# A change to a kernel

A Trainium2 kernel in raw Bass. Each change is traced through the code before it is run; then its result is given, and at the end why.

## The inputs

From the reference program:

~~~python
D_MODEL = 1024
BATCH = 1
SEQ = 256
DEPTH = 2
HEAD_DIM = 64
A_HEADS = 8
A_KV_HEADS = 2
B_GROUPS = ((128, 1), (512, 4), (2048, 16))
B_HEADS_PER_GROUP = 4
B_HEADS = len(B_GROUPS) * B_HEADS_PER_GROUP
GRID_W = 64
ROPE_THETA = 10000.0
Q_BLOCK = 128
N_EXPERTS = 16
N_GROUPS = 4
EXPERTS_PER_GROUP = N_EXPERTS // N_GROUPS
TOP_K = 2
D_EXPERT = 256
LN_EPS = 1e-5
RMS_EPS = 1e-6
DN_ALPHA = (2.0 * DEPTH) ** 0.25
DN_BETA = (8.0 * DEPTH) ** -0.25
A_Q = A_HEADS * HEAD_DIM
A_KV = A_KV_HEADS * HEAD_DIM
B_W = B_HEADS * HEAD_DIM
B_OUT = B_HEADS_PER_GROUP * HEAD_DIM
N_IN = A_Q + 2 * A_KV + 3 * B_W + 2 * D_MODEL
IN_SPLITS = (A_Q, A_Q + A_KV, A_Q + 2 * A_KV, A_Q + 2 * A_KV + B_W,
             A_Q + 2 * A_KV + 2 * B_W, A_Q + 2 * A_KV + 3 * B_W)
CHUNK = 64
N_A_LAYERS = max(1, DEPTH // 2)
N_B_LAYERS = DEPTH - N_A_LAYERS
GLA_HEADS = 4
GLA_DK = D_MODEL // 2 // GLA_HEADS
GLA_DV = D_MODEL // GLA_HEADS
GLA_GATE_RANK = 16
GLA_GATE_TAU = 16.0
DIFF_HEADS = 8
def setup_inputs(seed=0):
    out = dict(first_inputs(seed))
    for name, value in second_inputs(seed + 1).items():
        if name != "x":
            out[name + "_2"] = value
    return out
def setup_inputs(seed=0):
    import zlib
    import numpy as np
    out = dict(_drawn_inputs(seed))
    spreads = {}
    factors = {'b_ada': 3.032,
     'q_norm_g': 8.0,
     'k_norm_g': 8.0,
     'a_b_gate_2': 4.058,
     'a_g_norm_2': 7.878,
     'b_lam_k1_2': 2.88,
     'b_lam_q2_2': 64.0,
     'b_lam_k2_2': 200.0,
     'b_g_sub_2': 22.014,
     'moe_b_group_2': 7.162,
     'moe_b_router_2': 8.0}
    for name, (base, spread) in spreads.items():
        noise = np.random.default_rng([zlib.crc32(name.encode()), seed]).standard_normal(out[name].shape)
        drawn = base * np.exp(spread * noise) if base else spread * noise
        out[name] = jnp.asarray(drawn.astype(out[name].dtype))
    for name, factor in factors.items():
        out[name] = (out[name] * factor).astype(out[name].dtype)
    return out
~~~

## The kernel

This version passes the check below. Parts that the changes do not touch are left out, as marked.

~~~python
import math
from contextlib import ExitStack
import numpy as np
import concourse.bass as bass
from concourse import mybir
F32 = mybir.dt.float32
F32R = mybir.dt.float32r
BF16 = mybir.dt.bfloat16
I32 = mybir.dt.int32
ALU = mybir.AluOpType
ACT = mybir.ActivationFunctionType
AX = mybir.AxisListType.X
P = 128
T = 256
TT = T // P
D = 1024
KD = D // P
DEPTH = 2
# ... lines 19 to 23 left out
NE = 16
F_1, F_2 = 256, 512
CHUNK = 64
GH, GDK, GDV = 4, 128, 256
LR = 16
DH = 8
DDV = 128
# ... lines 31 to 38 left out
W = 512
SLOT = 4096
RING = 4
ADA_SLOTS = 6 * D // W
IN_SLOTS = 6
GATE_SLOTS = 4
CAP = P // 2
PAIRS = NE // 2
# ... lines 47 to 49 left out
ADA_IN_MIXER = [[(0, n) for n in range(4, 10)] + [(1, n) for n in range(4)] + [(0, 10), (0, 11)],
                [(1, n) for n in range(4, ADA_SLOTS)]]
# ... lines 52 to 54 left out
ATTENTION_SLOTS = [
    (("ada", 0), ("gate", 0), ("ada", 1), ("gate", 1), ("ada", 2), ("gate", 2), ("ada", 3), ("gate", 3), ("ada", 4)),
    (("ada", 0), ("gate", 0), ("ada", 1), ("gate", 1), ("ada", 2), ("gate", 2), ("gate", 3))]
ADA_AT_STEP = [3, 1]
# ... lines 59 to 64 stand in the diff
    [("ada_first", len(ADA_FIRST))]
# ... lines 66 to 70 left out
    SLOTS[_name] = N_SLOTS
    N_SLOTS += _n
CONST = {}
N_CONST = 0
for _name, _n in (("ident", P), ("eps_ln", 1), ("eps_rms", 1), ("one", 1), ("cos", TT * 32), ("sin", TT * 32),
                  ("later", P), ("before", P), ("place", CAP), ("in_chunk", 2), ("visible", 3 * P),
                  ("behind", 16), ("fold", 32), ("bucket", W), ("dist0", TT * T), ("dist1", T), ("dist2", T),
                  ("spare", W)):
# ... lines 79 to 82 left out
for _name, _n in (("qn0", HD), ("qn1", HD), ("kn0", HD), ("kn1", HD), ("router_bias", NE),
                  ("lq1", HD), ("lk1", HD), ("lq2", HD), ("lk2", HD), ("b_group0", 4),
                  ("b_router0", NE), ("b_group1", 4), ("b_router1", NE)):
# ... lines 86 to 90 left out
for _name, _n in (("c", KD), ("router", KD * 32), *((f"mix{l}", 2 * KD) for l in range(DEPTH)),
# ... lines 92 to 94 left out
    N_COLS += _n
# ... lines 96 to 102 stand in the diff
    return SLOTS[f"in{l}"] + b + sum(x < b for x in ADA_BEHIND_IN[l])
# ... lines 104 to 106 left out
def ada_index(l, i):
    return len(ADA_BEHIND_IN[l]) + i
# ... lines 109 to 112 left out
MOE_NAMES = ("moe0", "moe1", "moe2", "moe3")
def pair_slots(fc):
    return fc + fc // 2
# ... lines 116 to 118 left out
    def made(self, sem):
        self.own[sem.name] = self.own.get(sem.name, 0) + 1
        return self.own[sem.name]
    def seen(self, sem, n=1):
        self.others[sem.name] = self.others.get(sem.name, 0) + n
        return self.others[sem.name]
# ... lines 125 to 127 left out
    def take(self):
        self.j += 1
        return self.j - 1
def nth(j):
# ... lines 132 to 138 stand in the diff
BANKS = RING + len(OPEN)
def ring_order():
    banks, rounds, last = [], [], [-RING + b for b in range(RING)] + [None] * len(OPEN)
# ... lines 142 to 150 left out
        last[b] = s
# ... lines 152 to 156 left out
    for first, end in OPEN.get(b, ()):
# ... lines 158 to 164 left out
def build(nc, x, consts, vecs, cols, rows, ln_vecs, stream, rel_rows, out):
    with ExitStack() as ctx:
        def sb(name, n, parts=P):
            return ctx.enter_context(nc.sbuf_tensor(name, [parts, n], F32))
        def sb_twin(name, n, parts=P):
            at = -(-nc.sbuf_base // 32) * 32
            return sb(name, n, parts), nc.alloc_sbuf_tensor_at(f"{name}_r", [parts, n], F32R, offset=at)
        def sem(name):
            return ctx.enter_context(nc.semaphore(name))
# ... lines 174 to 176 left out
        cst, cst_r = sb_twin("cst", N_CONST + 2 * D)
        vec, col = sb("vec", N_VECS - N_EARLY_VECS), sb("col", N_COLS - N_EARLY_COLS)
        gain_sb = cst[:, N_CONST:N_CONST + 2 * D]
        early, early_r = sb_twin("early", SLOT)
# ... lines 181 to 183 left out
        ada_lo = early_r[:, N_ROWS:N_ROWS + 2 * W]
        ada_hi = cst_r[:, CONST["spare"][0]:CONST["spare"][0] + W]
# ... lines 186 to 188 left out
        ones_r = ctx.enter_context(nc.sbuf_tensor("ones", [P, P], F32R))
        ones = ones_r[:, :].bitcast(F32)
# ... lines 191 to 197 stand in the diff
        CHOSEN = chosen_h[:, :].rearrange("p (t n) -> p t n", t=TT)
        overflow = ctx.enter_context(nc.sbuf_tensor("overflow", [P, 1], I32))
        neg_max, exp_sum, share = sb("neg_max", 8), sb("exp_sum", 8), sb("share", 8)
        lam = sb("lam", 8)
        route_w = sb("route_w", KD * 32)
        row_sums = sb("row_sums", 8 * 32)
# ... lines 204 to 206 left out
        area, area_r = sb_twin("area", 18432)
# ... lines 208 to 210 left out
        ring.append(early[:, :])
# ... lines 212 to 217 stand in the diff
            return cst[:, o:o + n]
# ... lines 219 to 223 left out
        def column(name, a=KD):
            o, n = COLS[name]
            return col_at(o, n).rearrange("p (a b) -> p a b", a=a)
# ... lines 227 to 229 left out
        def rows_(name, parts):
            o, n = ROWS[name]
            return row[0:parts, o:o + n]
# ... lines 233 to 238 stand in the diff
        def cut(o, a, b):
# ... lines 240 to 255 left out
        SEL = ht_r[:, :].rearrange("p (t n) -> p t n", t=TT)
        SEL_F = ht_r[:, :].bitcast(F32).rearrange("p (t n) -> p t n", t=TT)
        BACK = mt_r[:, :].rearrange("p (a t) -> p a t", a=PAIRS)
        X_HI = area_r[:, 0:2048].rearrange("p (t n) -> p t n", t=TT)
        X_LO = xn_r[:, :].rearrange("p (t n) -> p t n", t=TT)
# ... lines 261 to 266 left out
        ALL_DOWN, ALL_SILU, ALL_ACT = xn_sb[:, 0:1024], xn_sb[:, 1024:1280], xn_sb[:, 1280:1536]
        GK, GV, GR = cut(0, TT, W), cut(1024, TT, D), cut(3072, TT, D)
# ... lines 269 to 275 stand in the diff
        SB2 = [area[:, 6144 + 1024 * i:6144 + 1024 * (i + 1)] for i in range(2)]
# ... lines 277 to 284 left out
        work = [ctx.enter_context(nc.psum_tensor(f"work{i}", [P, W], F32)) for i in range(4)]
        acc = [ctx.enter_context(nc.psum_tensor(f"acc{i}", [P, W], F32)) for i in range(4)]
        LATE_BANKS = [acc[0], work[3]]
        FIRST_BANKS = [work[1:3], [acc[3], work[3]]]
        slot_loaded = [sem(f"slot_loaded{i}") for i in range(BANKS)]
        slot_used = [sem(f"slot_used{i}") for i in range(BANKS)]
        bank_filled = [sem(f"bank_filled{i}") for i in range(4)]
        bank_drained = [sem(f"bank_drained{i}") for i in range(4)]
        acc_filled, acc_drained = sem("acc_filled"), sem("acc_drained")
        first_loaded, inputs_loaded, tables_loaded, consts_set = (
# ... lines 295 to 301 stand in the diff
        scores_ready, scores_taken, flip_ready, pt_by_dve, pt_by_act = (
            sem(n) for n in ("scores_ready", "scores_taken", "flip_ready", "pt_by_dve", "pt_by_act"))
# ... lines 304 to 309 left out
        logit_ready, comb_ready = sem("logit_ready"), sem("comb_ready")
# ... lines 311 to 319 stand in the diff
            sem(n) for n in ("sel_ready", "gathered", "xg_by_act", "xg_by_dve"))
# ... lines 321 to 324 left out
        half_summed, y_hi_ready, y_lo_ready = (
# ... lines 326 to 332 stand in the diff
        kv_ready, o_ready, o_taken, gla_ready, gla_flipped, gla_mt_ready = (
# ... lines 334 to 340 left out
        N_FIRST, N_INPUTS = 3, 1
# ... lines 342 to 345 left out
        def slot_free(s):
            if s in FREED_BY_JOB:
                return FREED_BY_JOB[s]
            b = RING_BANK[s]
            return slot_used[b], sum(RING_BANK[q] == b and q not in FREED_BY_JOB for q in range(s + 1))
        @block.gpsimd
        def _(pool):
# ... lines 353 to 355 left out
            def load_ln(n):
                if n:
                    pool.wait_ge(ln_used, n)
                pool.dma_start(LNV, bass.AP(ln_vecs.tensor, n * 2 * D, [[0, P], [D, 2], [1, D]]))\
# ... lines 360 to 368 stand in the diff
                .then_inc(tables_loaded, 16)
# ... lines 370 to 372 left out
            def ada(l, i):
# ... lines 374 to 380 left out
                for half in (SLOT // 2, SLOT // 4):
                    pool.wait_ge(pool_chain, n_chain[0] + 1)
                    n_chain[0] += 1
                    pool.tensor_tensor(w[:, 0:half], w[:, 0:half], w[:, half:2 * half], ALU.add).then_inc(pool_chain, 1)
# ... lines 385 to 393 stand in the diff
                pool.tensor_tensor(X_LO[:, 0, :], XN[:, 0, :], X_HI[:, 0, :], ALU.subtract).then_inc(x_lo_ready, 1)
            pool.wait_ge(act_chain, 1)
# ... lines 396 to 409 left out
        def _(pe):
# ... lines 411 to 416 left out
            def part_transposed(k):
                if transposed_jobs and k % 2 == 0:
                    pe.wait_ge(*transposed_jobs.pop(0))
# ... lines 420 to 432 left out
            def flipped(dst, src, w, c0, last=None, ks=KD, k0=0, n=P):
                for k in range(ks):
                    part_transposed(k)
                    ins = pe.matmul(dst, w[:, k, c0:c0 + n], src[:, k0 + k, :], start=k == 0, stop=k == ks - 1)
                if last is not None:
                    ins.then_inc(last, 1)
                return ins
# ... lines 440 to 447 left out
            def flip_tokens(t, banks=None):
                for half in range(2):
                    pe.wait_ge(xn_ready, C.seen(xn_ready))
                    bank = banks[half] if banks else acc[t + 2 * half]
                    for k in range(4):
                        c = (4 * half + k) * P
                        ins = pe.transpose(bank[:, k * P:(k + 1) * P], XN[:, t, c:c + P], ident)
                    ins.then_inc(xt_flipped, 1)
# ... lines 456 to 462 left out
            def await_tokens():
                transposed_jobs.extend((ht_by_act, C.seen(ht_by_act)) for _ in range(KD // 2))
# ... lines 465 to 526 left out
            def moe(number, fc):
# ... lines 528 to 538 left out
                pe.matmul(work[1][:, 0:NE], ones_h[:, :], CHOSEN[:, 1, :], start=False, stop=True).then_inc(counted, 1)
                if number < DEPTH:
# ... lines 541 to 553 stand in the diff
                    gather(0, kk, work[kk])
# ... lines 555 to 594 left out
# ... lines 595 to 602 stand in the diff
                    for f in range(fc):
# ... lines 604 to 724 left out
            def ada_sums(l, n, bank, filled):
# ... lines 726 to 734 stand in the diff
                    ins = pe.matmul(bank[:, :], one_hot.to_broadcast([ADA_SLOTS, P]), bias, start=False, stop=True)
# ... lines 736 to 747 left out
            def ada_after_in(l, b):
                for (layer, n), at in zip(ADA_IN_MIXER[l], ADA_SUMMED_AFTER_IN[l]):
                    if at != b:
                        continue
# ... lines 752 to 773 stand in the diff
                    await_tokens()
                    wait_acc_free()
                for b in range(IN_SLOTS):
# ... lines 777 to 811 left out
                    else:
# ... lines 813 to 819 stand in the diff
# ... lines 820 to 981 left out
# ... lines 982 to 994 stand in the diff
# ... lines 995 to 1213 left out
        def _(sp):
# ... lines 1215 to 1223 stand in the diff
                sp.wait_ge(*slot_free(max(s for s in range(SLOTS["v"]) if RING_BANK[s] == RING + 1)))
# ... lines 1225 to 1247 left out
        def _(act):
            C = Counts()
            J = Jobs()
            act.wait_ge(first_loaded, 16 * N_FIRST)
            act.activation(silu_c[:, :], col_at(0, KD), ACT.Silu).then_inc(act_chain, 1)
# ... lines 1253 to 1259 stand in the diff
                j = J.take()
                act.wait_ge(bank_filled[j % 4], nth(j))
                src = work[j % 4][parts[0]:parts[1], 0:n] if src is None else src(work[j % 4])
                act.activation(dst, src, func, scale=scale).then_inc(bank_drained[j % 4], 1)
                return j
# ... lines 1265 to 1289 left out
            def norm_root(t, norms=1):
                for _ in range(norms):
                    act.wait_ge(var_ready, C.seen(var_ready))
                    act.activation(std[:, t:t + 1], mean_var[:, 2 * t + 1:2 * t + 2], ACT.Sqrt, bias=const("eps_ln")).then_inc(std_ready, 1)
# ... lines 1294 to 1329 left out
            def moe(number, fc, func, scale, shift):
# ... lines 1331 to 1347 left out
                def pair(p):
# ... lines 1349 to 1353 left out
                        take_gathered(p // 2 + 1, p % 2 * 2, bank, 4 + 2 * p)
# ... lines 1355 to 1364 stand in the diff
                    for t in range(TT):
                        act.wait_ge(rest["steps_done"], t + 1)
# ... lines 1367 to 1440 left out
            def ada_take(s, n):
                bank, drained, _ = fill()
                a = ada_acc[:, (n % 2) * W:(n % 2 + 1) * W]
                act.activation(a[:, 0:T], bank[:, 0:T], ACT.Copy).then_inc(slot_used[RING_BANK[s]], 1)
                act.activation(a[:, T:W], bank[:, T:W], ACT.Copy).then_inc(drained, 1)
# ... lines 1446 to 1457 stand in the diff
            ada_finish(*ADA_FIRST[2])
# ... lines 1459 to 1569 left out
# ... lines 1570 to 1576 stand in the diff
            act.activation(REL8[:, 0:1], REL8[:, 0:1], ACT.Copy).then_inc(rel_row_ready, 1)
# ... lines 1578 to 1689 left out
        def _(dve):
# ... lines 1691 to 1741 left out
            def residual_part(b, gain, order, summed=None):
# ... lines 1743 to 1748 left out
                else:
                    tmp = XN[:, t, n * W:(n + 1) * W]
                    dve.tensor_tensor(tmp, acc[b][:, :], GAIN[:, gain, n * W:(n + 1) * W], ALU.mult).then_inc(acc_drained, 1)
                    dve.wait_ge(acc_drained, C.made(acc_drained))
# ... lines 1753 to 1759 stand in the diff
                        residual_part(2 * n + t, gain, order)
                        stats(t, n)
# ... lines 1762 to 1767 stand in the diff
                        dve.wait_ge(ln_loaded, C.seen(ln_loaded, 16))
                    full_norm(t)
                    if then == "out":
                        dve.tensor_copy(scrap[:, 24 + t:25 + t], X[:, t, 0:1]).then_inc(out_ready, 1)
                        C.made(out_ready)
                    else:
                        for n in range(2):
                            stats(t, n)
                        moments(t)
                        take_root(t)
                        normalised(t)
                acc_seen[0] += 4
# ... lines 1780 to 1801 left out
            def split_rows_second():
                weighed, other = (area[:, o:o + 256].rearrange("p (k n) -> p k n", k=KD) for o in (0, 256))
                for l in range(DEPTH):
                    w, (g, b) = column(f"route{l}"), norm_columns(2 * l + 1)
                    sums = [area[:, 512 + 64 * l + 32 * i:512 + 64 * l + 32 * (i + 1)] for i in range(2)]
                    weigh(weighed, w, g)
                    weigh(other, w, b)
                    after(sum_blocks(sums[0], weighed))
                    ins = sum_blocks(sums[1], other)
                    if l:
                        ins.then_inc(rows_split, 1)
                    else:
                        after(ins)
            def rows_to_route(number, gain):
# ... lines 1816 to 1827 left out
                for t in range(TT):
# ... lines 1829 to 1863 left out
                    dve.tensor_tensor(both, drop, rstd[:, t:t + 1], ALU.mult).then_inc(tokens_scaled, 1)
                acc_seen[0] += 4
# ... lines 1866 to 1871 stand in the diff
                return route[:, i * 32:i * 32 + a * n].rearrange("p (a n) -> p a n", a=a)
# ... lines 1873 to 1893 left out
            def combine(scores, divisor):
# ... lines 1895 to 1900 left out
                if divisor is not None:
                    dve.tensor_tensor(top, top, divisor, ALU.mult).then_inc(dve_chain, 1)
# ... lines 1903 to 1909 stand in the diff
                scores = route_logit[:, 0:TT * NE].rearrange("p (t n) -> p t n", t=TT)
# ... lines 1911 to 1954 left out
            def experts(number, fc, scale, shift, before_combine, combine_now, between=()):
                rest = REST[number]
                before_pairs = PAIRS * number
# ... lines 1958 to 1965 stand in the diff
                                      place[:, :, 4 * d:4 * d + 4, None].to_broadcast([P, TT, 4, CAP]),
                                      const("place")[:, None, None, :].to_broadcast([P, TT, 4, CAP]),
                                      ALU.is_equal).then_inc(sel_ready, 1)
                def take_gathered(double, kk, bank, job):
                    dve.wait_ge(gathered, 16 * number + job + 1)
                    for k in range(2):
                        kd = 2 * kk + k
                        ins = dve.tensor_scalar(XG[double % 2][:, kd, :], bank[:, k * 4 * CAP:(k + 1) * 4 * CAP],
# ... lines 1974 to 1979 stand in the diff
# ... lines 1980 to 1988 left out
                def slot_combs(first, last, bank):
                    half = 1 if first else 0
# ... lines 1991 to 1998 stand in the diff
# ... lines 1999 to 2001 left out
                def pair(p):
# ... lines 2003 to 2011 left out
                    if p == 1:
# ... lines 2013 to 2018 stand in the diff
                    steps = 2 * fc
                    over_comb = rt(8)
                    for t in range(TT):
                        dve.tensor_tensor(XN[:, t, :], X_HI[:, t, :], X_LO[:, t, :], ALU.add).then_inc(rest["rest_ready"], 1)
                    dve.tensor_scalar(over_comb, place, CAP + 0.5, None, ALU.is_gt).then_inc(rest["product"], 1)
                    dve.wait_ge(rest["product"], 1)
                    dve.tensor_tensor(over_comb, over_comb, route_comb, ALU.mult).then_inc(rest["rest_ready"], 1)
                    dve.wait_ge(rest["comb_spread"], TT + PAIRS)
                    with dve.Fori(0, PAIRS) as i:
# ... lines 2028 to 2038 stand in the diff
# ... lines 2039 to 2045 left out
            def ada(s, n, layer=None, split=None):
# ... lines 2047 to 2053 left out
                for k in range(1, KD):
                    done = ada_ready if k == KD - 1 and split is None else dve_chain
                    dve.scalar_tensor_tensor(a, w[:, k, :], silu_c[:, k:k + 1], a, ALU.mult, ALU.add).then_inc(done, 1)
# ... lines 2057 to 2063 stand in the diff
                    dve.wait_ge(dve_chain, C.made(dve_chain))
# ... lines 2065 to 2068 left out
                    dve.tensor_tensor(ada_lo[:, (n % 2) * W:(n % 2 + 1) * W], a, ada_hi[:, :], ALU.subtract).then_inc(ada_ready, 1)
                    dve.wait_ge(ada_ready, C.made(ada_ready))
# ... lines 2071 to 2079 stand in the diff
                stats(t, 1)
                moments(t)
# ... lines 2082 to 2087 stand in the diff
                for j in js:
                    dve.wait_ge(bank_drained[j % 4], nth(j))
# ... lines 2090 to 2100 left out
                    dve.tensor_copy(before_h[:, :], const("before"))
# ... lines 2102 to 2214 left out
                split_rows_first(l)
# ... lines 2216 to 2224 stand in the diff
                dve.tensor_tensor(TMP[:, 0:HD], vector_(f"lq{i + 1}"), vector_(f"lk{i + 1}"), ALU.mult).then_inc(dve_chain, 1)
# ... lines 2226 to 2298 left out
            dve.wait_ge(gla_ready, 3)
# ... lines 2300 to 2306 stand in the diff
            for t in range(TT):
# ... lines 2308 to 2403 left out
            dve.wait_ge(half_ready, 4)
# ... lines 2405 to 2411 stand in the diff
    c = np.zeros((P, N_CONST), np.float32)
# ... lines 2413 to 2433 left out
    rel = np.arange(W - 1) - (T - 1)
# ... lines 2435 to 2457 left out
def kernel(**inputs):
# ... lines 2459 to 2467 left out
        fc = gate.shape[2] // P
# ... lines 2469 to 2514 left out
    cols = np.concatenate(
# ... lines 2516 to 2519 left out
        + [blocked(a["a_w_in_2"][0][:, 6 * W:]), a["b_g_sub_2"][0].reshape(DDV, 1), a["a_g_norm_2"][0].reshape(KD, P).T]
# ... lines 2521 to 2528 stand in the diff
        a["q_norm_g"][0], a["q_norm_g"][1], a["k_norm_g"][0], a["k_norm_g"][1], a["router_bias"],
# ... lines 2530 to 2545 left out
~~~

## The check

Each version is built for the chip and then run in the instruction-level simulator with its race detector on. The run must end, and the outputs must be finite and agree with the reference within bounds. A version can fail by a data race, a semaphore race, a deadlock, NaN or inf, wrong values, a read of memory that it has not written, or a refusal by the build. The simulator fills memory that was never written with NaN and refuses most reads of bytes that still belong to an earlier tile.

## Change 1, to the kernel above

~~~diff
--- before.py
+++ after.py
@@ -59,6 +59,7 @@
 ADA_BY_DVE = [1, 0]
 ADA_LATE = [10, 11]
 ADA_SPLIT = [4, 5]
+ADA_ROWS = [ADA_LATE[0], *range(1, ADA_LATE[0]), 0, *range(ADA_LATE[0] + 1, ADA_SLOTS)]
 SLOTS = {}
 N_SLOTS = 0
 for _name, _n in (
@@ -96,7 +97,7 @@
 N_EARLY_COLS = COLS["route0"][0]
 ROWS = {}
 N_ROWS = 0
-for _name, _n in (("ada0", W), ("ada1", W), ("gate2", W), ("b_gate", W), ("rel", DH)):
+for _name, _n in (("ada0", W), ("ada1", W), ("gate2", W), ("gate2_again", W), ("rel", DH)):
     ROWS[_name] = (N_ROWS, _n)
     N_ROWS += _n
 def in_slot(l, b):
@@ -132,7 +133,7 @@
     return j // 4 + 1
 OPEN = {RING: ((SLOTS["moe0"] + 2, SLOTS["in1"]), (SLOTS["moe1"] + 2, N_SLOTS)),
         RING + 1: ((SLOTS["moe0"] + 2, SLOTS["in1"]), (SLOTS["moe1"] + 2, SLOTS["gla_in"]),
-                   (SLOTS["moe2"] + 4, SLOTS["v"]), (SLOTS["moe3"] + 4, N_SLOTS)),
+                   (SLOTS["moe2"] + 7, SLOTS["v"]), (SLOTS["moe3"] + 7, N_SLOTS)),
         RING + 2: ((SLOTS["gla_in"] + 3, N_SLOTS),),
         RING + 3: ((0, SLOTS["ada0_0"]),),
         RING + 4: ((SLOTS["gla_out"], N_SLOTS),)}
@@ -191,7 +192,7 @@
         stat = sb("stat", TT * 12)
         mean_var = sb("mean_var", TT * 2)
         std, rstd = sb("std", 32), sb("rstd", 32)
-        route = sb("route", 24 * TT * NE)
+        route, route_r = sb_twin("route", 24 * TT * NE)
         comb_slot = sb("comb_slot", PAIRS)
         before_h, ones_h, chosen_h = (ctx.enter_context(nc.sbuf_tensor(n, [P, w], BF16))
                                       for n, w in (("before_h", P), ("ones_h", P), ("chosen_h", TT * NE)))
@@ -212,6 +213,7 @@
         def tiles(t, a):
             return t[:, :].rearrange("p (a b) -> p a b", a=a)
         X, XN, MT, HT = tiles(x_sb, TT), tiles(xn_sb, TT), tiles(mt_sb, KD), tiles(ht_sb, KD)
+        LATE_HI = cst_r[:, N_CONST + D:N_CONST + 2 * D].rearrange("p (i n) -> p i n", i=2)
         GAIN, LNV = gain_sb.rearrange("p (a b) -> p a b", a=2), tiles(ln_sb, 2)
         def const(name):
             o, n = CONST[name]
@@ -233,6 +235,7 @@
         ident = const("ident")
         ROUTE_W = route_w[:, :].rearrange("p (k n) -> p k n", k=KD)
         route_comb = route[:, 20 * 32:21 * 32].rearrange("p (t n) -> p t n", t=TT)
+        COMB_PARTS = route_r[:, 18 * 32:20 * 32].rearrange("p (t n) -> p t n", t=TT)
         route_logit = route[:, 21 * 32:22 * 32]
         ROW_TERM, LOGITS = route[:, 9 * 32:9 * 32 + 40], route[:, 9 * 32 + 40:9 * 32 + 80]
         route_exp = route[:, 22 * 32:22 * 32 + TT * 20]
@@ -269,7 +272,7 @@
         GQT = cut(5120, GH, T)
         STATE = [cut(6144 + 1024 * c, GH, GDV) for c in range(T // CHUNK)]
         LOGA = cut(10240, TT, W)
-        LRT = area[0:LR, 11264:11264 + T]
+        LRT = area[:, 11264:11264 + T]
         DECAY = area[:, 11520:11536].rearrange("p (h t c) -> p h t c", h=GH, t=TT)
         SQ = cut(12288, GH, GDV)
         QT2, KT2, V2 = cut(0, 2 * 4, T), cut(2048, 2 * 4, T), cut(4096, TT, D)
@@ -295,7 +298,7 @@
             sem(n) for n in ("first_loaded", "inputs_loaded", "tables_loaded", "consts_set"))
         act_chain, dve_chain, pool_chain = sem("act_chain"), sem("dve_chain"), sem("pool_chain")
         ln_loaded, ln_used, rows_loaded = sem("ln_loaded"), sem("ln_used"), sem("rows_loaded")
-        ada_ready, ada_used, silu_spread = (sem(n) for n in ("ada_ready", "ada_used", "silu_spread"))
+        ada_ready, ada_used = (sem(n) for n in ("ada_ready", "ada_used"))
         ada_by_pool, late_filled, late_drained = (sem(n) for n in ("ada_by_pool", "late_filled", "late_drained"))
         fill_filled = [sem(f"fill_filled{i}") for i in range(3)]
         fill_drained = [sem(f"fill_drained{i}") for i in range(3)]
@@ -311,9 +314,9 @@
         xt_flipped, ht_by_act, raw_taken = (sem(n) for n in ("xt_flipped", "ht_by_act", "raw_taken"))
         parts_summed, parts_by_act, logits_summed, logits_made, scores_made = (
             sem(n) for n in ("parts_summed", "parts_by_act", "logits_summed", "logits_made", "scores_made"))
-        rows_split, rows_ready, tokens_scaled = sem("rows_split"), sem("rows_ready"), sem("tokens_scaled")
-        counted, place_ready, counts_read = sem("counted"), sem("place_ready"), sem("counts_read")
-        exp_ready, lse_ready = sem("exp_ready"), sem("lse_ready")
+        rows_split, tokens_scaled = sem("rows_split"), sem("tokens_scaled")
+        counted, counts_read = sem("counted"), sem("counts_read")
+        exp_ready, y_scaled = sem("exp_ready"), sem("y_scaled")
         chosen_ready, overflow_ready = sem("chosen_ready"), sem("overflow_ready")
         x_hi_ready, x_lo_ready = (sem(n) for n in ("x_hi_ready", "x_lo_ready"))
         sel_ready, gathered, xg_by_act, xg_by_dve = (
@@ -326,7 +329,7 @@
             sem(n) for n in ("half_summed", "y_hi_ready", "y_lo_ready"))
         def overflow_sems(name):
             return dict((what, sem(f"{name}_{what}")) for what in (
-                "rest_ready", "steps_done", "comb_spread", "loaded", "summed", "silu", "product", "act"))
+                "rest_ready", "steps_done", "comb_spread", "loaded", "summed", "silu", "product", "act") + (("gained",) if name in MOE_NAMES[:DEPTH] else ()))
         REST = [overflow_sems(f"moe{i}") for i in range(4)]
         gate_abs, gate_log, log_decay_ready, k_decayed, state_ready = (
             sem(n) for n in ("gate_abs", "gate_log", "log_decay_ready", "k_decayed", "state_ready"))
@@ -360,9 +363,11 @@
                     .then_inc(ln_loaded, 16)
             pool.wait_ge(slot_loaded[RING_BANK[3]], 16 * nth_round(3))
             pool.dma_start(row[:, :], rows).then_inc(rows_loaded, 16)
-            for i, n in enumerate(ADA_SPLIT):
-                at = 32 * (i + 1)
+            for at, n in ((32, ADA_SPLIT[0]), (64, ADA_SPLIT[1]), (96, ADA_LATE[1])):
                 pool.dma_start(early[at:at + 1, 0:DEPTH * W], rows[n:n + 1, 0:DEPTH * W]).then_inc(rows_loaded, 16)
+            o, again = ROWS["gate2"][0], ROWS["gate2_again"][0]
+            for g in range(32, P, 32):
+                pool.dma_start(early[g:g + 32, o:o + W], rows[:, again:again + W]).then_inc(rows_loaded, 16)
             pool.wait_ge(slot_loaded[RING_BANK[5]], 16 * nth_round(5))
             pool.dma_start(vec_early, bass.AP(vecs.tensor, 0, [[0, P], [1, N_EARLY_VECS]])).then_inc(tables_loaded, 16)
             pool.dma_start(vec[:, :], bass.AP(vecs.tensor, N_EARLY_VECS, [[0, P], [1, N_VECS - N_EARLY_VECS]]))\
@@ -385,9 +390,26 @@
                 n_chain[0] += 1
                 pool.wait_ge(pool_chain, n_chain[0])
                 pool.wait_ge(ada_used, n - 1)
-                pool.tensor_tensor(a, w[:, 0:W], w[:, W:2 * W], ALU.add).then_inc(ada_by_pool, 1)
-                n_done[0] += 1
-                pool.wait_ge(ada_by_pool, n_done[0])
+                layer, piece = ADA_IN_MIXER[l][ada_index(l, i)]
+                late = piece in ADA_LATE
+                done, count = (pool_chain, n_chain) if late else (ada_by_pool, n_done)
+                pool.tensor_tensor(a, w[:, 0:W], w[:, W:2 * W], ALU.add).then_inc(done, 1)
+                count[0] += 1
+                pool.wait_ge(done, count[0])
+                if late:
+                    i = ADA_LATE.index(piece)
+                    row_at = slice(96 * i, 96 * i + 1)
+                    pool.wait_ge(rows_loaded, 16 * 7)
+                    pool.tensor_tensor(a[row_at, :], a[row_at, :], early[row_at, layer * W:(layer + 1) * W], ALU.add)\
+                        .then_inc(pool_chain, 1)
+                    n_chain[0] += 1
+                    pool.wait_ge(pool_chain, n_chain[0])
+                    pool.tensor_copy(LATE_HI[:, i, :], a).then_inc(pool_chain, 1)
+                    n_chain[0] += 1
+                    pool.wait_ge(pool_chain, n_chain[0])
+                    pool.tensor_tensor(ada_lo[:, (n % 2) * W:(n % 2 + 1) * W], a, LATE_HI[:, i, :], ALU.subtract).then_inc(ada_by_pool, 1)
+                    n_done[0] += 1
+                    pool.wait_ge(ada_by_pool, n_done[0])
                 pool.memset(scrap[:, n:n + 1], 0.0).then_inc(slot_used[RING_BANK[s]], 1)
             def low_part(number):
                 pool.wait_ge(x_hi_ready, TT * number + 1)
@@ -541,13 +563,21 @@
                     pe.wait_ge(late_drained, len(ADA_LATE) * (number + 1))
                 def gather(double, kk, bank):
                     pe.wait_ge(sel_ready, 4 * number + double + 1)
-                    for k in range(2):
+                    parts = [(x_part, t) for x_part in (X_HI, X_LO) for t in range(TT)]
+                    steps = [(k, n) for k in range(2) for n in range(4)]
+                    first = double == 0 and kk == 0
+                    if first:
+                        steps = [(k, n) for k in range(2) for n in range(3)] + [(k, 3) for k in range(2)]
+                    for i, (k, n) in enumerate(steps):
+                        if first and i == 6:
+                            pe.wait_ge(x_lo_ready, TT * (number + 1))
+                        x_part, t = parts[n]
                         c = (2 * kk + k) * P
-                        for n, (x_part, t) in enumerate((x_part, t) for x_part in (X_HI, X_LO) for t in range(TT)):
-                            ins = pe.matmul(bank[:, k * 4 * CAP:(k + 1) * 4 * CAP], x_part[:, t, c:c + P],
-                                            SEL[:, t, double * 4 * CAP:(double + 1) * 4 * CAP], start=n == 0, stop=n == 3)
+                        ins = pe.matmul(bank[:, k * 4 * CAP:(k + 1) * 4 * CAP], x_part[:, t, c:c + P],
+                                        SEL[:, t, double * 4 * CAP:(double + 1) * 4 * CAP], start=n == 0 and not (first and k), stop=n == 3 and (k == 1 or not first))
                     ins.then_inc(gathered, 1)
-                pe.wait_ge(x_lo_ready, TT * (number + 1))
+                pe.wait_ge(x_hi_ready, TT * (number + 1))
+                pe.wait_ge(x_lo_ready, TT * number + 1)
                 for kk in range(KD // 2):
                     if kk == 1:
                         pe.wait_ge(counts_read, number + 1)
@@ -595,8 +625,8 @@
                 def sum_combs(first, last, bank):
                     for p in range(first, last):
                         for t in range(TT):
-                            ins = pe.matmul(bank[:, p * NE:(p + 1) * NE], SEL_F[:, t, p * 2 * CAP:(p + 1) * 2 * CAP],
-                                            route_comb[:, t, :], start=t == 0, stop=t == TT - 1)
+                            ins = pe.matmul(bank[:, p * 2 * NE:(p + 1) * 2 * NE], SEL[:, t, p * 2 * CAP:(p + 1) * 2 * CAP],
+                                            COMB_PARTS[:, t, :], start=t == 0, stop=t == TT - 1)
                     ins.then_inc(comb_summed, 1)
                 def flip_act(p):
                     pe.wait_ge(act_ready, before_pairs + p + 1)
@@ -726,9 +756,10 @@
                 a = ada_acc[:, (ada_done[0] % 2) * W:(ada_done[0] % 2 + 1) * W]
                 ada_done[0] += 1
                 bias, one_hot = rows_(f"ada{l}", ADA_SLOTS), cst[0:ADA_SLOTS, n:n + 1]
-                if l and n in ADA_SPLIT:
+                if l and n in ADA_SPLIT or n in ADA_LATE:
                     lo = ada_lo[:, ((ada_done[0] - 1) % 2) * W:((ada_done[0] - 1) % 2 + 1) * W]
-                    pe.matmul(bank[:, :], ones_r[:, :], ada_hi[:, :], start=True, stop=False)
+                    hi = LATE_HI[:, ADA_LATE.index(n), :] if n in ADA_LATE else ada_hi[:, :]
+                    pe.matmul(bank[:, :], ones_r[:, :], hi, start=True, stop=False)
                     ins = pe.matmul(bank[:, :], ones_r[:, :], lo, start=False, stop=True)
                 elif (n // 2) % 3 == 2:
                     pe.matmul(bank[:, :], ones[:, :], a, start=True, stop=False)
@@ -752,22 +783,23 @@
                     pe.wait_ge(ada_ready, C.seen(ada_ready))
                     j, bank, filled = begin()
                     ada_sums(layer, n, bank, filled)
-            pe.wait_ge(rows_split, C.seen(rows_split))
-            pe.matmul(work[0][:, 0:4 * 32], ones[:, :], area[:, 512:640], start=True, stop=True).then_inc(rows_ready, 1)
-            pe.wait_ge(silu_spread, 1)
+            pe.wait_ge(inputs_loaded, 16 * N_INPUTS)
+            for t in range(TT):
+                flip_tokens(t, FIRST_BANKS[t])
+                await_tokens()
+            pe.wait_ge(act_chain, 2)
             s = SLOTS["ada_first"]
             parts_0 = ada_parts(s)
             parts_1 = ada_parts(s + 1)
             ada_finish(*ADA_FIRST[0], parts_0)
+            pe.wait_ge(rows_split, C.seen(rows_split))
+            pe.matmul(work[0][:, 0:4 * 32], ones[:, :], area[:, 512:640], start=True, stop=True).then_inc(scores_ready, 1)
             parts_2 = ada_parts(s + 2)
             ada_finish(*ADA_FIRST[1], parts_1)
-            pe.wait_ge(inputs_loaded, 16 * N_INPUTS)
-            for t in range(TT):
-                flip_tokens(t, FIRST_BANKS[t])
-                await_tokens()
             parts_3 = ada_parts(s + 3)
             ada_finish(*ADA_FIRST[2], parts_2)
             ada_finish(*ADA_FIRST[3], parts_3)
+            pe.wait_ge(rows_split, C.seen(rows_split))
             for l in range(DEPTH):
                 if l:
                     flip_tokens(0)
@@ -813,7 +845,7 @@
                         two_flipped(s, 0)
                         two_flipped(s, T, last_use=True)
                     if l == 0 and b == 1:
-                        pe.wait_ge(rows_loaded, 16 * 3)
+                        pe.wait_ge(rows_loaded, 16 * 7)
                     ada_after_in(l, b)
                 def gate(i):
                     s = SLOTS[f"gate{i // 2}_{l}"]
@@ -982,13 +1014,17 @@
             flip_tokens(1)
             await_tokens()
             j, bank, filled = begin()
-            flipped(bank[0:LR, 0:T], HT, column("lr"), 0, filled, n=LR)
+            for k in range(KD):
+                part_transposed(k)
+                g = 32 * (k % 4)
+                ins = pe.matmul(bank[g:g + LR, 0:T], column("lr")[:, k, :], HT[:, k, :], start=k < 4, stop=k >= 4)
+            ins.then_inc(filled, 1)
             one_natural(s, 0, W, 1, last_use=True)
             pe.wait_ge(bank_drained[j % 4], nth(j))
             for t in range(TT):
                 j, bank, filled = begin()
-                pe.matmul(bank[:, :], LRT[:, t * P:(t + 1) * P], rows_("gate2", LR), start=True, stop=False)
-                pe.matmul(bank[:, :], ones[0:1, :], rows_("b_gate", 1), start=False, stop=True).then_inc(filled, 1)
+                o = ROWS["gate2"][0]
+                pe.matmul(bank[:, :], LRT[:, t * P:(t + 1) * P], early[:, o:o + W], start=True, stop=True).then_inc(filled, 1)
             weights(s + 1)
             two_flipped(s + 1, 0)
             two_flipped(s + 1, T, last_use=True)
@@ -1215,9 +1251,9 @@
             sp.dma_start(col_early, cols[:, 0:N_EARLY_COLS]).then_inc(first_loaded, 16)
             sp.dma_start(cst[:, 0:N_EARLY], consts[:, 0:N_EARLY]).then_inc(first_loaded, 16)
             sp.dma_start(col[:, :], cols[:, N_EARLY_COLS:N_COLS]).then_inc(first_loaded, 16)
+            sp.dma_start(X, x.rearrange("(t p) d -> p t d", p=P)).then_inc(inputs_loaded, 16)
             sp.dma_start(slot(0)[:, :], stream[0, :, :]).then_inc(slot_loaded[RING_BANK[0]], 16)
             sp.dma_start(slot(1)[:, :], stream[1, :, :]).then_inc(slot_loaded[RING_BANK[1]], 16)
-            sp.dma_start(X, x.rearrange("(t p) d -> p t d", p=P)).then_inc(inputs_loaded, 16)
             sp.dma_start(slot(2)[:, :], stream[2, :, :]).then_inc(slot_loaded[RING_BANK[2]], 16)
             def load_rel_bias():
                 sp.wait_ge(rel_stored, 16)
@@ -1253,7 +1289,8 @@
             C.made(act_chain)
             act.wait_ge(consts_set, 2)
             act.activation(silu_wide[:, :].rearrange("p (k n) -> p k n", k=KD)[:, :, 0], col_at(0, KD), ACT.Silu)\
-               .then_inc(silu_spread, 1)
+               .then_inc(act_chain, 1)
+            C.made(act_chain)
             last_ada = [None]
             warms = [0]
             def copy_out(dst, n=W, parts=(0, P), func=ACT.Copy, scale=1.0, src=None):
@@ -1355,10 +1392,15 @@
                     act.wait_ge(act_flipped, before_pairs + p + 1)
                     act.activation(ACTT[:, 0:fc * P], work[0][:, 0:fc * P], ACT.Copy).then_inc(act_t_ready, 1)
                     banks = [work[3], work[2]] if p % 2 else [work[1], work[2]]
-                    act.wait_ge(half_summed, before_pairs + p + 1)
+                    if number < DEPTH:
+                        act.wait_ge(y_scaled, 2 * (before_pairs + p) + 1)
+                    else:
+                        act.wait_ge(half_summed, before_pairs + p + 1)
                     act.activation(Y_HI[:, 0, :], banks[0][:, :], ACT.Copy).then_inc(y_hi_ready, 1)
-                    s = s0 + (p + 1) * per_pair - 1
-                    act.wait_ge(*slot_free(s))
+                    if number < DEPTH:
+                        act.wait_ge(y_scaled, 2 * (before_pairs + p) + 2)
+                    else:
+                        act.wait_ge(*slot_free(s0 + (p + 1) * per_pair - 1))
                     act.activation(Y_HI[:, 1, :], banks[1][:, :], ACT.Copy).then_inc(y_hi_ready, 1)
                 def all_tokens():
                     steps, ks = 2 * fc, KD // fc
@@ -1446,12 +1488,12 @@
             def ada_finish(l, n):
                 ada_out(l, n, *fill())
             s = SLOTS["ada_first"]
+            act.wait_ge(inputs_loaded, 16 * N_INPUTS)
+            for t in range(TT):
+                norm_root(t)
             ada_take(s, 0)
             ada_take(s + 1, 1)
             ada_finish(*ADA_FIRST[0])
-            act.wait_ge(inputs_loaded, 16 * N_INPUTS)
-            for t in range(TT):
-                norm_root(t)
             ada_take(s + 2, 2)
             ada_finish(*ADA_FIRST[1])
             ada_take(s + 3, 3)
@@ -1570,7 +1612,11 @@
             copy_out(REL8, W, (0, DH))
             act.wait_ge(bank_drained[(J.j - 1) % 4], nth(J.j - 1))
             copy_out(GK[:, 0, :])
-            copy_out(LRT, T, (0, LR))
+            j = J.take()
+            act.wait_ge(bank_filled[j % 4], nth(j))
+            for g in range(0, P, 32):
+                ins = act.activation(LRT[g:g + LR, :], work[j % 4][g:g + LR, 0:T], ACT.Copy)
+            ins.then_inc(bank_drained[j % 4], 1)
             copy_out(GK[:, 1, :])
             for t in range(TT):
                 J.take()
@@ -1753,7 +1799,7 @@
                     done = dve_chain if summed is None else summed
                     dve.scalar_tensor_tensor(xs, xs, ALPHA, tmp, ALU.mult, ALU.add).then_inc(done, 1)
                     dve.wait_ge(done, C.made(done))
-            def residual_norm(gain, then):
+            def residual_norm(gain, then, before_last=None):
                 order = (0, 1, 2, 3)
                 for t in range(TT):
                     for n in range(2):
@@ -1762,6 +1808,8 @@
                     moments(t)
                     if then == "columns":
                         take_root(t)
+                        if t and before_last is not None:
+                            before_last()
                         normalised(t)
                         continue
                     if t == 0:
@@ -1866,6 +1914,7 @@
                 tile_logits(1).then_inc(logits_made, 1)
                 dve.wait_ge(logits_made, C.made(logits_made))
             def low_part(number):
+                dve.wait_ge(x_lo_ready, TT * number + 1)
                 dve.wait_ge(x_hi_ready, TT * (number + 1))
                 dve.tensor_tensor(X_LO[:, 1, :], XN[:, 1, :], X_HI[:, 1, :], ALU.subtract).then_inc(x_lo_ready, 1)
             def rt(i, a=TT, n=NE):
@@ -1903,7 +1952,11 @@
                     dve.wait_ge(dve_chain, C.made(dve_chain))
                 dve.reciprocal(top, top).then_inc(dve_chain, 1)
                 dve.wait_ge(dve_chain, C.made(dve_chain))
-                dve.tensor_tensor(route_comb, share, top[:, :, None].to_broadcast([P, TT, NE]), ALU.mult).then_inc(comb_ready, 1)
+                dve.tensor_tensor(route_comb, share, top[:, :, None].to_broadcast([P, TT, NE]), ALU.mult).then_inc(dve_chain, 1)
+                dve.wait_ge(dve_chain, C.made(dve_chain))
+                dve.tensor_copy(COMB_PARTS[:, :, 0:NE], route_comb).then_inc(dve_chain, 1)
+                dve.wait_ge(dve_chain, C.made(dve_chain))
+                dve.tensor_tensor(COMB_PARTS[:, :, NE:2 * NE], route_comb, COMB_PARTS[:, :, 0:NE], ALU.subtract).then_inc(comb_ready, 1)
                 dve.wait_ge(comb_ready, C.made(comb_ready))
             def route_first(l):
                 dve.wait_ge(scores_made, l + 1)
@@ -1958,8 +2011,8 @@
                 dve.wait_ge(counted, 2 * number + 1)
                 place, chosen = rt(13), CHOSEN
                 dve.scalar_tensor_tensor(place, work[2][:, 0:TT * NE].rearrange("p (t n) -> p t n", t=TT), 1.0, chosen,
-                                         ALU.add, ALU.mult).then_inc(place_ready, 1)
-                dve.wait_ge(place_ready, number + 1)
+                                         ALU.add, ALU.mult).then_inc(dve_chain, 1)
+                dve.wait_ge(dve_chain, C.made(dve_chain))
                 top = route[:, 7 * 32 + 16:7 * 32 + 17]
                 def select(d):
                     dve.tensor_tensor(SEL[:, :, d * 4 * CAP:(d + 1) * 4 * CAP].rearrange("p t (e n) -> p t e n", e=4),
@@ -1974,6 +2027,7 @@
                                                 scale[:, kd:kd + 1], shift[:, kd:kd + 1], ALU.mult, ALU.add)
                     ins.then_inc(xg_by_dve, 1)
                 select(0)
+                low_part(number)
                 dve.wait_ge(counted, 2 * number + 2)
                 dve.tensor_reduce(top, work[1][:, 0:NE], AX, ALU.max).then_inc(counts_read, 1)
                 dve.wait_ge(counts_read, number + 1)
@@ -1991,8 +2045,8 @@
                     dve.wait_ge(comb_summed, 2 * number + half + 1)
                     for e in range(2):
                         a = e * CAP
-                        src = bank[a:a + CAP, first * 18:last * 18].rearrange("p (a b) -> p a b", b=18)[:, :, e]
-                        ins = dve.tensor_copy(comb_slot[a:a + CAP, first:last], src)
+                        src = bank[a:a + CAP, first * 34:last * 34].rearrange("p (a b) -> p a b", b=34)
+                        ins = dve.tensor_reduce(comb_slot[a:a + CAP, first:last], src[:, :, e:e + NE + 1:NE], AX, ALU.add)
                     ins.then_inc(comb_slot_ready, 1)
                     dve.wait_ge(comb_slot_ready, 2 * number + half + 1)
                 def backs(b):
@@ -2013,6 +2067,14 @@
                         slot_combs(2, PAIRS, work[1])
                     banks = [work[3], work[2]] if p % 2 else [work[1], work[2]]
                     for n in range(2):
+                        if number < DEPTH:
+                            if n == 0:
+                                dve.wait_ge(half_summed, before_pairs + p + 1)
+                            else:
+                                dve.wait_ge(*slot_free(SLOTS[MOE_NAMES[number]] + (p + 1) * pair_slots(fc) - 1))
+                            dve.tensor_tensor(banks[n][:, :], banks[n][:, :], GAIN[:, 1, n * W:(n + 1) * W], ALU.mult)\
+                               .then_inc(y_scaled, 1)
+                            dve.wait_ge(y_scaled, 2 * (before_pairs + p) + n + 1)
                         dve.wait_ge(y_hi_ready, 2 * (before_pairs + p) + n + 1)
                         dve.tensor_tensor(Y_LO[:, n, :], banks[n][:, :], Y_HI[:, n, :], ALU.subtract).then_inc(y_lo_ready, 1)
                 def all_tokens():
@@ -2028,11 +2090,17 @@
                         for step in range(steps):
                             e = step // fc
                             dve.wait_ge(rest["silu"], i * steps + (step + 1))
+                            if number < DEPTH:
+                                dve.wait_ge(rest["loaded"], i * (steps * 16 * (2 * fc + 1)) + (step + 1) * 16 * (2 * fc + 1))
+                                dve.tensor_tensor(ALL_DOWN, ALL_DOWN, GAIN[:, 1, :], ALU.mult).then_inc(rest["gained"], 1)
+                                dve.wait_ge(rest["gained"], i * steps + (step + 1))
                             dve.tensor_tensor(ALL_ACT, ALL_SILU, work[0][:, T:2 * T], ALU.mult).then_inc(rest["product"], 1)
                             dve.wait_ge(rest["product"], i * steps + (step + 2))
                             dve.tensor_tensor(ALL_ACT, ALL_ACT, COMB[:, bass.ds(i * 2 + e, 1), :].rearrange("p a t -> p (a t)"),
                                               ALU.mult).then_inc(rest["act"], 1)
                 slot_combs(0, 2, work[2])
+                if number < DEPTH:
+                    dve.wait_ge(late_drained, len(ADA_LATE) * (number + 1))
                 for p in range(PAIRS):
                     if p == 4:
                         dve.wait_ge(overflow_ready, C.own[overflow_ready.name])
@@ -2057,7 +2125,7 @@
                     dve.wait_ge(done, C.made(done))
                 dve.memset(scrap[:, n:n + 1], 0.0).then_inc(slot_used[RING_BANK[s]], 1)
                 if split is not None:
-                    dve.wait_ge(rows_loaded, 16 * 3)
+                    dve.wait_ge(rows_loaded, 16 * 7)
                     at = 32 * (split + 1)
                     dve.tensor_tensor(a[at:at + 1, :], a[at:at + 1, :], early[at:at + 1, layer * W:(layer + 1) * W], ALU.add)\
                         .then_inc(dve_chain, 1)
@@ -2071,9 +2139,6 @@
             def ada_behind_in(l, i):
                 layer, piece = ADA_IN_MIXER[l][i]
                 ada(ada_slot(l, i), ada_before(l) + i, layer, ADA_SPLIT.index(piece) if l and piece in ADA_SPLIT else None)
-            split_rows_second()
-            dve.wait_ge(rows_ready, 1)
-            dve.tensor_copy(row_sums[:, 4 * 32:8 * 32], work[0][:, 0:4 * 32])
             dve.wait_ge(inputs_loaded, 16 * N_INPUTS)
             for t in range(TT):
                 stats(t, 0)
@@ -2082,6 +2147,9 @@
             for t in range(TT):
                 take_root(t)
                 normalised(t)
+            split_rows_second()
+            dve.wait_ge(scores_ready, C.seen(scores_ready))
+            dve.tensor_copy(row_sums[:, 4 * 32:8 * 32], work[0][:, 0:4 * 32]).then_inc(rows_split, 1)
             for l in range(DEPTH):
                 ada_behind_in(l, 0)
                 js = [J.take() for _ in range(3)]
@@ -2216,9 +2284,11 @@
                 rows_to_route(l, 0)
                 scale, shift = mod_col[:, 3 * KD:4 * KD], mod_col[:, 2 * KD:3 * KD]
                 route_first(l)
-                low_part(l)
                 experts(l, F_1 // P, scale, shift, lambda: None, combine_first)
-                residual_norm(1, "norm" if l < DEPTH - 1 else "columns")
+                if l < DEPTH - 1:
+                    residual_norm(None, "norm")
+                else:
+                    residual_norm(None, "columns", lambda: dve.memset(LRT, 1.0))
             for t in range(TT):
                 row_norm(t)
             for i in range(2):
@@ -2300,7 +2370,6 @@
             weigh(ROUTE_W, column("route0"), norm_columns(1)[0])
             rows_to_route(2, None)
             route_second(0)
-            low_part(2)
             rows = [lambda: row_norm(0), lambda: row_norm(1)]
             experts(2, F_2 // P, *norm_columns(1), before_exps, combine_second, rows)
             residual_norm(None, "columns")
@@ -2405,7 +2474,6 @@
             weigh(ROUTE_W, column("route1"), norm_columns(3)[0])
             rows_to_route(3, None)
             route_second(1)
-            low_part(3)
             experts(3, F_2 // P, *norm_columns(3), before_exps, combine_second, rows)
             residual_norm(None, "out")
 def constants():
@@ -2521,8 +2589,9 @@
         + [v.reshape(KD, P).T for v in (a["ln2_g"][1], a["ln2_b"][1], *(
             a[n][l][i] for l, i in ((0, 0), (0, 1), (1, 0)) for n in ("ln_g_2", "ln_b_2")))], 1)
     rows = np.zeros((32, N_ROWS), a["b_ada"].dtype)
-    for name, m in (("ada0", a["b_ada"][0].reshape(ADA_SLOTS, W)), ("ada1", a["b_ada"][1].reshape(ADA_SLOTS, W)),
-                    ("gate2", a["a_w_gate2_2"][0]), ("b_gate", a["a_b_gate_2"]), ("rel", a["rel_table_2"])):
+    for name, m in (*((f"ada{l}", a["b_ada"][l].reshape(ADA_SLOTS, W)[ADA_ROWS]) for l in range(DEPTH)),
+                    ("gate2", np.concatenate([a["a_w_gate2_2"][0], a["a_b_gate_2"].reshape(1, W)])),
+                    ("gate2_again", a["a_w_gate2_2"][0]), ("rel", a["rel_table_2"])):
         o, n = ROWS[name]
         rows[:m.shape[0], o:o + n] = m
     vecs = np.concatenate([v.reshape(-1) for v in (
~~~

### Trace

1. Hunks in order.
- `ADA_ROWS` reorders the b_ada rows: 10 first, 0 at row 10. `gate2_again` replaces `b_gate` (512 wide, `N_ROWS` unchanged). Bank RING+1 opens at moe2+7 and moe3+7.
- `route` gains an F32R twin; `LATE_HI` names the second half of the gain buffer; `COMB_PARTS` is route columns 576 to 640; `LRT` grows to 128 partitions.
- Semaphores: `silu_spread`, `rows_ready`, `place_ready` and `lse_ready` go; `y_scaled` and two `gained` come.
- Pool: six extra row DMAs in place of two; late pieces split high and low.
- PE: `gather` reordered, `sum_combs` in F32R, late pieces by hi/lo, start-up flips first, lr projection over four quadrants.
- SP loads X earlier. ACT: `act_chain` twice, `y_scaled` waits, roots first, four LRT copies.
- DVE: `low_part` moves into `experts`, gain multiplied into y and `ALL_DOWN`, `COMB_PARTS` written, `split_rows_second` later, LRT memset.
- Host rows follow `ADA_ROWS`.

2. Do the row counts agree? The pool issues one DMA of `row`, three single rows at 32, 64, 96, and three 32-partition blocks of `gate2_again`. That is seven, and every printed waiter (PE, DVE, pool) asks 16 * 7. The rows written at 32, 64 and 96 take columns 0 to 1024; the gate2 blocks take 1024 to 1536; `ada_lo` begins at N_ROWS = 2056. No overlap, inside 4096.

3. Is the late bias added once, from the right row? For piece 10, `i` is 0 and `row_at` is partition 0: row 0 holds piece 10 by `ADA_ROWS`. For piece 11, partition 96 was loaded from rows[11], which holds piece 11. Split pieces 4 and 5 keep rows 4 and 5. The PE then sums `hi` and `lo` over partitions by `ones_r` without the bias matmul. It is added once.

4. What of piece 0, now in row 10? `one_hot = cst[0:ADA_SLOTS, n:n+1]` still picks row n, so n = 0 would pick piece 10's bias. (1, 0) does pass through `ada_sums`. The printed bias matmul stands under `(n // 2) % 3 == 2`, that is n = 4, 5, 10, 11. The branch for n = 0 is left out (736 to 747). What is printed: the four `ADA_FIRST` pieces finish before any wait on `rows_loaded`, so these biases cannot come from `rows`. That suggests pieces 0 to 3 take bias from columns, though the line that would settle it is not printed. This stays the chief doubt.

5. Does the pool overwrite `LATE_HI` while GAIN[:, 1] is read? Layer 0 writes it at mixer indices 10 and 11, before moe0. In layer 1 the pieces are indices 6 and 7. `pool.wait_ge(ada_used, n - 1)` needs PE uses inside layer 1, and the PE gets there only after `xn_ready`, set by DVE after its moe0 gain reads. ACT's write of the finished gain comes after the matmul that read the same half, and half i holds piece 10 + i. Ordered. Each dependent pool step waits its own count, which also satisfies the Q7 rule the Trainium skill gives on its GPSIMD page.

6. Start-up: are the flipped banks overwritten by the ada jobs now behind them? `FIRST_BANKS` are work[1], work[2], acc[3], work[3]. `ada_take` uses `fill()`, with three `fill_filled` semaphores apart from the work rotation. The old order already ran parts_3 and two finishes with the flips pending, and by the printed code these banks stay undrained until the modulation is ready. The row matmul uses work[0]. DVE normalises first, ACT does its roots first, PE flips, then DVE splits rows: no cycle.

7. `rows_split` counts: the split gives 1, the copy out of work[0] gives 2; PE waits 1, then 2. Its second wait holds PE back from work[0] until DVE has read it. `scores_ready` now gets one extra increment, taken by DVE through `C.seen`. The later waits on it are left out; if DVE is the waiter the count carries on. `act_chain` reaches 2 only after the spread silu, so PE's wait is exact.

8. `gather` with double 0, kk 0: i = 0 to 2 write k = 0, i = 3 to 5 write k = 1, then n = 3 for both. Only k = 0, n = 0 has start. That clears the whole 2 KiB bank's bits, so k = 1's first matmul overwrites, as the Trainium skill's PSUM page allows for disjoint columns. LO of t = 0 is guarded by `TT * number + 1`; LO of t = 1 by `TT * (number + 1)`. Could DVE's increment meet the first wait? `dve.wait_ge(x_lo_ready, TT * number + 1)` forces the pool's to come first. DVE selects, then makes the low part, while PE needs `counts_read` only at kk = 1: no cycle.

9. `sum_combs`: pair p fills columns 32p to 32p + 32. `slot_combs` strides 34, so pair p, e reads 34p + e and 34p + e + 16: expert 2p + e, high and low. For p = 7, e = 1 the last is 255, written. The view ends at 272, inside the bank. `COMB_PARTS` is 64 columns, two token tiles of 32, just before `route_comb` at 640; each DVE step waits its predecessor. Scratch users of rt(18) and rt(19) are not all printed.

10. `y_scaled`: for number 0, pair 0, DVE waits `half_summed` 1, scales, makes 1; ACT waits 1 and copies; DVE waits `y_hi_ready` 1. For n = 1, DVE waits the slot release, makes 2, ACT waits 2. Pair 7 of moe1 ends at 32, matching 2 * 15 + 2. One PSUM input and one SBUF input are legal for VectorE. The gain is guarded by `late_drained`. `residual_norm(None, ...)` then applies none again, and the overflow path scales `ALL_DOWN` after `loaded` and before `act`. Consistent.

11. The lr projection: quadrant g sums k and k + 4, with start at k < 4. Zero regions are per bank and quadrant, so the four groups are independent. ACT copies 16 rows of each, and its FIFO makes the last increment cover all. LRT's other rows are 1.0 from a memset before `normalised(1)`, whose `xn_ready` precedes the PE jobs ACT waits for. Those rows meet zeros, except row 16, which meets the bias. Partitions 32 to 127 of gate2 carry `gate2_again`, zero from row 16. The sum is right and every byte is written. The memset follows DVE's wait for the last moe1 accumulation.

12. Weighing: no printed line fails. The riskiest new access is the pool's write of `LATE_HI` over the gain, closed by `pool.wait_ge(ada_used, n - 1)`. The largest unseen risk is the bias row for (1, 0), which would give wrong values, and next the unseen waits on `scores_ready`. The forecast is a pass, with wrong values the likeliest failure.

Verdict before the run: it passes the check (chance of passing: 66 in 100).

### Result

The version passed the check. It also gave the right result on a Trainium2 chip.

## Why change 1 passed

A near version failed with a data race:

~~~text
PsumBankConflict: PSUM bank conflict (core 0): PE WRITE(work0) and the earlier DVE READ(work0) both use PSUM bank 0, partitions 0-31, and nothing orders them: the earlier instruction is DVE instruction #21 and engine PE is only synchronized with DVE instructions through #20.
Prior Instruction I-8724 : DVE TensorCopy wait:S[scores_ready]>=1 out=[dt.float32@row_sums_set+128:[[256, 128], [1, 128]]] in=[dt.float32@work0_set:[[512, 128], [1, 128]]] 
[cut]
~~~

From that version to this one:

~~~diff
--- before.py
+++ after.py
@@ -800,4 +800,5 @@
             ada_finish(*ADA_FIRST[2], parts_2)
             ada_finish(*ADA_FIRST[3], parts_3)
+            pe.wait_ge(rows_split, C.seen(rows_split))
             for l in range(DEPTH):
                 if l:
@@ -2149,5 +2150,5 @@
             split_rows_second()
             dve.wait_ge(scores_ready, C.seen(scores_ready))
-            dve.tensor_copy(row_sums[:, 4 * 32:8 * 32], work[0][:, 0:4 * 32])
+            dve.tensor_copy(row_sums[:, 4 * 32:8 * 32], work[0][:, 0:4 * 32]).then_inc(rows_split, 1)
             for l in range(DEPTH):
                 ada_behind_in(l, 0)
~~~

The riskiest move is the row sum in work[0]. In the kernel before the change, DVE copied `work[0]` out before it normalised the tokens. PE's `flip_tokens` waits on `xn_ready` from that later DVE work, so it also covered the copy.

Now the flips come first, and `split_rows_second()` and the copy stand after `normalised(t)`. `xn_ready` no longer says anything about the copy. The increment `.then_inc(rows_split, 1)` on the copy, with PE's second `pe.wait_ge(rows_split, C.seen(rows_split))` before `for l in range(DEPTH)`, restores the order: the split makes 1, the copy makes 2, and PE waits for 1, then 2.

The near version lacks exactly these. Its message names the copy as DVE #21, waiting on `scores_ready` >= 1, while PE is synchronised only through #20, so PE's next write to work0 meets the read in bank 0, partitions 0-31. The message reports such an unordered pair, and the Trainium skill's PSUM page gives the rule: two engines on one bank and quadrant at once collide on the chip, and software must order them. No cycle follows, because the copy needs only the PE matmul, which PE issues before its second wait.

The trace in hindsight. Step 7 decided it: it counts `rows_split` to 1 and 2 and says the second wait "holds PE back from work[0] until DVE has read it", which is what the near version lacked. Recounted: seven row DMAs, N_ROWS 2056, last comb column 255 inside a view ending at 272, and `y_scaled` reaching 32 for pair 7 of moe1.

Step 4 left the bias of piece (1, 0) to unseen lines, step 7 the later `scores_ready` counts, and step 9 the users of rt(18) and rt(19). The passing run settles these for the checked inputs. Steps 5 and 6 also leaned on unprinted parts of `ada_out`, `begin` and `fill`.

To carry over. When a read of a PSUM bank moves past the instruction whose semaphore used to cover it, look for a new increment on that read itself or on a later compute instruction of its engine, and a wait on it before the other engine's next write to the bank.
